# A change to a kernel

A Trainium2 kernel in raw Bass. Each change is traced through the code before it is run; then its result is given, and at the end why.

## The inputs

From the reference program:

~~~python
D_MODEL = 2048
BATCH = 1
SEQ = 512
DEPTH = 1
DEC_BATCH = 1
DEC_SEQ = 64
PAST_LEN = 512
CHUNK = 64
LEFT_CHUNKS = 8
ATT_WINDOW = LEFT_CHUNKS * CHUNK
BAND = ATT_WINDOW + CHUNK
D_ATT = D_MODEL // 2
D_SSM = D_MODEL - D_ATT
HEAD_DIM = 64
N_ATT_HEADS = D_ATT // HEAD_DIM
REL_CLIP = 2 * CHUNK
SSM_GROUP = 16
N_SSM_GROUPS = D_SSM // SSM_GROUP
SSM_STATE = 64
PEER_HEADS = 8
PEER_TOPK = 16
N_KEYS = 128
N_EXPERTS = N_KEYS * N_KEYS
PEER_DKEY = 256
PEER_DHALF = PEER_DKEY // 2
PEER_BLOCK = 128
DN_ALPHA = (2.0 * DEPTH) ** 0.25
DN_BETA = (8.0 * DEPTH) ** -0.25
LN_EPS = 1e-5
RMS_EPS = 1e-6
kernel_name = 'hybrid_stream_encoder_chunkattn_s5_peer_step'
~~~

The reference program's inputs, by name, type and shape:

~~~text
x_prompt: float32 [1, 512, 2048]
x_sample: float32 [1, 64, 2048]
cache_attn_k: float32 [1, 1, 512, 16, 64]
cache_attn_v: float32 [1, 1, 512, 16, 64]
state_ssm_re: float32 [1, 1, 64, 64]
state_ssm_im: float32 [1, 1, 64, 64]
w_in: float32 [1, 2048, 4096]
rel_bias: float32 [1, 16, 257]
norm_attn_g: float32 [1, 1024]
ssm_a_re: float32 [1, 64, 64]
ssm_a_im: float32 [1, 64, 64]
ssm_log_dt: float32 [1, 64]
ssm_b_re: float32 [1, 64, 64, 16]
ssm_b_im: float32 [1, 64, 64, 16]
ssm_c_re: float32 [1, 64, 16, 64]
ssm_c_im: float32 [1, 64, 16, 64]
ssm_d: float32 [1, 64, 16]
ssm_glu_w: float32 [1, 64, 16, 16]
ssm_glu_b: float32 [1, 64, 16]
norm_ssm_g: float32 [1, 1024]
w_out: float32 [1, 2048, 2048]
ln1_g: float32 [1, 2048]
ln1_b: float32 [1, 2048]
peer_wq: float32 [1, 2048, 2048]
peer_keys: float32 [1, 8, 2, 128, 128]
peer_u: float32 [1, 16384, 2048]
peer_v: float32 [1, 16384, 2048]
ln2_g: float32 [1, 2048]
ln2_b: float32 [1, 2048]
~~~

## The kernel

This version passes the check below. Parts that the changes do not touch are left out, as marked.

~~~python
import math
from contextlib import ExitStack
import numpy as np
import concourse.bass as bass
from concourse import mybir
F32 = mybir.dt.float32
U32 = mybir.dt.uint32
ALU = mybir.AluOpType
ACT = mybir.ActivationFunctionType
AX = mybir.AxisListType
P = 128
D = 2048
KT = D // P
TP, TS = 512, 64
T = TP + TS
CH = 64
H, DH = 16, 64
NPAIR = H // 2
REL = 128
EXT = 6 * P
BW = TP + P
GRP, SG, SN = 64, 16, 64
SL = 8
CP, CS = TP // SL, TS // SL
C = CP + CS
GP = GRP // 2
NW = SL + 1
SLOTS = CP + 1 + CS + 1
PH, TOPK, NKEY = 8, 16, 128
KK = PH * TOPK
TILES = [(0, P), (P, P), (2 * P, P), (3 * P, P), (4 * P, TS)]
NT = len(TILES)
STEPS = [KK, KK, KK, KK, KK // 2]
GROUPS = [(0, P), (P, T - P)]
FIRST = 20
DURING = 2 * (NT - 1)
RING = 4
ALPHA = 2.0 ** 0.25
LN_EPS, RMS_EPS = 1e-5, 1e-6
NEG = -1e30
LOWEST = -3.0e38
MAGIC = 12582912.0
C1 = 6.28125
C2 = float(np.float32(2 * math.pi - C1))
C3 = float(np.float32(2 * math.pi - C1 - C2))
PI_IN = 3.1415925
class Chain:
    def __init__(self, eng, sem):
        self.eng, self.sem, self.n = eng, sem, 0
    def __call__(self, ins):
        ins.then_inc(self.sem, 1)
        self.n += 1
        self.eng.wait_ge(self.sem, self.n)
    def zero(self):
        if self.n:
            self.eng.sem_clear(self.sem)
        self.n = 0
def build(nc, a, o):
    ctx = ExitStack()
    with ctx:
        sem = lambda name: ctx.enter_context(nc.semaphore(name))
        arena = ctx.enter_context(nc.sbuf_tensor("arena", [P, 53120], F32))
        bank = [ctx.enter_context(nc.psum_tensor(f"bank{i}", [P, 512], F32)) for i in range(4)]
        acc = ctx.enter_context(nc.psum_tensor("acc", [P, 2048], F32))
        def at(off, n, parts=P):
            return arena[0:parts, off:off + n]
        X, UV, G, Q, K, V, R = 0, 9216, 14336, 18944, 23552, 28160, 32768
        W, TB, Z = 37504, 41600, 45696
# ... lines 69 to 95 left out
        KE = [at(E4 + 256 * j, 256, SG) for j in range(2)]
# ... lines 97 to 111 left out
        Mb = [at(X + 6208 + 1280 * j, 1280).rearrange("p (h c) -> p h c", h=2) for j in range(2)]
        St = [at(TB + 576 * j, 576) for j in range(2)]
        PT = [at(TB + 1152 + 640 * j, 640).rearrange("p (k n) -> p k n", k=5) for j in range(2)]
        GW = at(TB + 2432, 1024).rearrange("p (m n) -> p m n", m=8)
        st = [at(TB + 3456 + 4 * j, 4) for j in range(2)]
        yT = at(R, 8 * T).rearrange("p (m t) -> p m t", m=8)
        yTs = at(R, 8 * T).rearrange("p (m s c) -> p m s c", m=8, s=SL)
        sq = [at(G + 576 * j, T) for j in range(2)]
        gt = [at(G + 1152 + 576 * j, T) for j in range(2)]
        rs = [at(G + 2304 + 576 * j, T) for j in range(2)]
        attT = at(Q, 8 * T).rearrange("p (m t) -> p m t", m=8)
        mixT = at(K, KT * T).rearrange("p (m t) -> p m t", m=KT)
        x1 = at(X, NT * D).rearrange("p (t d) -> p t d", t=NT)
        xin = at(X + 10240, D)
        xhat = at(X + 12288, D)
        lng, lnb = at(G, D), at(G + 2048, D)
        qpT = mixT
        sAll = at(X + 10240, D)
        eq = at(X + 12288, D)
        ur = [at(b, D) for b in (TB, TB + 2048, Q, R)]
        vr = [at(b, D) for b in (W, W + 2048, Q + 2048, R + 2048)]
        F0 = Z + 448
        keysT = at(F0, 2048).rearrange("p (m n) -> p m n", m=16)
        dots, wts = (at(F0 + 2048 + 640 * i, 640) for i in range(2))
        idx = at(F0 + 3328, 640).bitcast(U32)
        F1 = F0 + 3968
        sh, sh2 = at(F1, 256), at(F1 + 256, 256)
        hv = at(F1 + 512, 32)
        hi = at(F1 + 544, 32).bitcast(U32)
        cv = at(F1 + 576, 16)
        ci = at(F1 + 592, 16).bitcast(U32)
        i12 = at(F1 + 608, 256).rearrange("p (c h k) -> p c h k", c=2, h=PH)
        topv = at(F1 + 864, 128).rearrange("p (h k) -> p h k", h=PH)
        topp = at(F1 + 992, 128).bitcast(U32)
        pos2 = at(F1 + 1120, 256)
        row = [at(F1 + 1376 + 128 * i, 128) for i in range(2)]
        hs8 = at(F1 + 1632, 8)
        stage = [at(F1 + 1640 + j, 1).bitcast(U32) for j in range(2 * RING)]
        bns = at(F1 + 1648, 24).rearrange("p (a b) -> p a b", a=4)
        bna = at(F1 + 1672, 2)
# ... lines 152 to 156 left out
        uscr = nc.dram_tensor("u_scratch", [1024, SL, C], F32).ap()
        yscr = nc.dram_tensor("y_scratch", [1024, SL, C], F32).ap()
        kext = nc.dram_tensor("kernel_scratch", [GRP, SG, 15 * SG], F32).ap()
        tscr = nc.dram_tensor("toeplitz_scratch", [GP, P, 2, P], F32).ap()
        cscr = nc.dram_tensor("c_scratch", [GP, P, 2, 2, P], F32).ap()
        escr = nc.dram_tensor("distance_scratch", [H, EXT], F32).ap()
        mscr = nc.dram_tensor("bias_scratch", [H, P, BW], F32).ap()
# ... lines 164 to 198 left out
        ln_in, xt_in, xin_free, mt_done, res_ready, var_ready, sd_ready, nb_ready, xh_ready, x1_ready, x1t_done, x1t_out = (
            sem(n) for n in ("ln_in", "xt_in", "xin_free", "mt_done", "res_ready", "var_ready", "sd_ready",
                             "nb_ready", "xh_ready", "x1_ready", "x1t_done", "x1t_out"))
        keys_in, ln2_in = sem("keys_in"), sem("ln2_in")
        score_done, score_out, score_used = sem("score_done"), sem("score_out"), sem("score_used")
        gx, ge = sem("gate_logits"), sem("gate_exp")
        idx_ready = sem("idx_ready")
        u_got = [sem(f"u_got{j}") for j in range(RING)]
        v_got = [sem(f"v_got{j}") for j in range(RING)]
        u_used, v_used = sem("u_used"), sem("v_used")
        dots_ready, act_ready, wts_ready = sem("dots_ready"), sem("act_ready"), sem("wts_ready")
# ... lines 210 to 213 left out
        NU = 10
        block = ctx.enter_context(nc.Block())
        @block.sync
        def _(sp):
            def slabs(first, count, src=None):
                src = first if src is None else src
                with sp.Fori(0, count // 2) as i:
                    for j in range(2):
                        sp.wait_ge(slab_done, first + 2 * i + j + 1)
                        sp.dma_start(wring[j].rearrange("p k c -> p (k c)"),
                                     a["w"][bass.ds(src + 2 * i + j, 1)].rearrange("a p n -> (a p) n")
                                     ).then_inc(w_in[j], 16)
            sp.wait_ge(bias_done, 1)
            sp.dma_start(xT, a["x_t"].rearrange("(k p) t -> p k t", p=P)).then_inc(x_in, 16)
            slabs(0, 32)
            sp.wait_ge(slab_done, 34)
            sp.wait_ge(mscr_made, 16)
            with sp.Fori(0, NPAIR // 2) as i:
                for b in range(2):
                    sp.wait_ge(pair_done, 2 * i + b + 1)
                    m = 2 * i + b
                    sp.dma_start(cK[b], a["ck"][bass.ds(m, 1)].rearrange("a p n -> (a p) n")).then_inc(a_in[b], 16)
                    sp.dma_start(cV[b].rearrange("p k n -> p (k n)"),
                                 a["cv"][bass.ds(m, 1)].rearrange("a p n -> (a p) n")).then_inc(a_in[b], 16)
                    sp.dma_start(Mb[b], mscr[bass.ds(2 * m, 2)].rearrange("h p c -> p h c")).then_inc(a_in[b], 16)
            slabs(32, 16)
            sp.wait_ge(cat_ready, 2)
            sp.dma_start(lng, a["ln1_g"].partition_broadcast(P)).then_inc(ln_in, 16)
            sp.dma_start(lnb, a["ln1_b"].partition_broadcast(P)).then_inc(ln_in, 16)
            def tokens(t):
                t0, n = TILES[t]
                for r0 in range(0, P, n):
                    sp.dma_start(xin[r0:r0 + n], a["x_tok"][t0:t0 + n, :]).then_inc(xt_in, 16)
            tokens(0)
            slabs(48, 16)
            sp.dma_start(keysT.rearrange("p m n -> p (m n)"), a["keys_t"]).then_inc(keys_in, 16)
            sp.dma_start(ident2, a["ident2"]).then_inc(keys_in, 16)
            slabs(64, 16, src=32)
            sp.wait_ge(score_used, 1)
            for t in range(1, NT):
                sp.wait_ge(xin_free, t)
                tokens(t)
            slabs(80, 16, src=48)
            sp.wait_ge(x1_ready, NT)
            sp.dma_start(lng, a["ln2_g"].partition_broadcast(P)).then_inc(ln2_in, 16)
            sp.dma_start(lnb, a["ln2_b"].partition_broadcast(P)).then_inc(ln2_in, 16)
            for t, (t0, n) in enumerate(TILES):
                sp.wait_ge(y_ready, t + 1)
                sp.dma_start(o["y"][t0:t0 + n, :], x1[0:n, t, :]).then_inc(outs, 16)
            sp.wait_ge(outs, 16 * (NT + 1))
            sp.wait_ge(kv_out, 32)
        @block.gpsimd
        def _(pool):
            link = Chain(pool, pool_chain)
            pool.sem_inc(u_used, RING)
            pool.sem_inc(v_used, RING)
            pool.wait_ge(ext_done, 1)
            pool.dma_start(escr, ext).then_inc(ext_stored, 16)
# ... lines 272 to 274 left out
            pool.wait_ge(ext_stored, 16)
            shifted = bass.AP(tensor=escr.tensor, offset=P - 1, ap=[[EXT, H], [-1, P], [1, BW]])
            pool.dma_start(mscr, shifted).then_inc(mscr_made, 16)
            pool.wait_ge(zeros_stored, 16)
            pool.sem_inc(bias_done, 1)
            link(nc.gpsimd.memset(CAz[0].rearrange("p r g n -> p (r g n)"), 0.0))
            link(nc.gpsimd.memset(CAz[1].rearrange("p r g n -> p (r g n)"), 0.0))
            pool.wait_ge(tables, 1)
            def ca_round(i):
# ... lines 284 to 322 left out
            for b in range(2):
                link(nc.gpsimd.memset(qz[b].rearrange("p h t -> p (h t)"), 0.0))
            link.zero()
            with pool.Fori(0, NPAIR // 2) as i:
                for b in range(2):
                    m = 2 * i + b
                    pool.wait_ge(pair_done, m + 1)
                    for hh in range(2):
                        s = slice(64 * hh, 64 * hh + 64)
                        link(nc.gpsimd.tensor_copy(qz[b][s, hh, :], qkv[s, bass.ds(m * T, T)]))
                    pool.sem_inc(qz_ready, 1)
                    pool.wait_ge(vt_done, m + 1)
                    link(nc.gpsimd.tensor_copy(vs, qkv[:, bass.ds(16 * T + m * T, T)]))
                    pool.sem_inc(vs_ready, 1)
                link.zero()
            pool.wait_ge(y_stored, 16 * SL)
            pool.dma_start(yT, yscr.rearrange("(m p) s c -> p m (s c)", p=P)).then_inc(y_moved, 16)
            link.zero()
            table = {0: a["peer_u"], 1: a["peer_v"]}
            for seg in range(NT + 1):
                if seg < NT:
                    pool.wait_ge(idx_ready, seg + 1)
                if seg == 0:
                    with pool.Fori(0, KK // 2) as i:
                        for j in range(2):
                            pool.wait_ge(u_used, 2 * i + j + RING - 1)
                            link(nc.gpsimd.tensor_copy(stage[j], idx[:, bass.ds(2 * i + j, 1)]))
                            pool.indirect_dma_start(
                                out=ur[j], out_offset=None, in_=table[0],
                                in_offset=bass.IndirectOffsetOnAxis(ap=stage[j], axis=0)).then_inc(u_got[j], 16)
                        link.zero()
                    pool.wait_ge(u_used, KK + RING)
                    continue
                link.zero()
                nu, nv = (STEPS[seg] if seg < NT else 0), (STEPS[seg - 1] if seg else 0)
                turns = max(nu, nv) // 8
                with pool.Fori(0, turns) as i:
                    for j in range(8):
                        for kind, t, per in ((0, seg, nu // turns), (1, seg - 1, nv // turns)):
                            if per == 0 or j * per % 8:
                                continue
                            jj = j * per // 8
                            ring, got, used = ((ur, u_got, u_used), (vr, v_got, v_used))[kind]
                            s = stage[RING * kind + jj % RING]
                            pool.wait_ge(used, t * KK + per * i + jj + 1)
                            link(nc.gpsimd.tensor_copy(s, idx[:, bass.ds(t * KK + per * i + jj, 1)]))
                            pool.indirect_dma_start(
                                out=ring[jj % RING], out_offset=None, in_=table[kind],
                                in_offset=bass.IndirectOffsetOnAxis(ap=s, axis=0)).then_inc(got[jj % RING], 16)
                    link.zero()
        @block.scalar
        def _(act):
            link = Chain(act, act_chain)
            act.sem_inc(slab_out, 2)
            act.sem_inc(pt_out, 2)
            act.sem_inc(gt_ready, 1)
            act.sem_inc(k_out, 1)
            act.sem_inc(s_out, 1)
            act.sem_inc(y_out, 2)
            act.sem_inc(vt_out, 1)
# ... lines 383 to 399 left out
            def product(n, b, dst, perm, scale=1.0):
                act.wait_ge(slab_done, n + 3)
                if perm:
                    nc.scalar.copy(dst[:, :, 0:CP], bank[b][:, :].rearrange("p (c s) -> p s c", s=SL))
                    nc.scalar.copy(dst[:, :, CP:C], bank[2 + b][:, 0:TS].rearrange(
                        "p (c s) -> p s c", s=SL)).then_inc(slab_out, 1)
                else:
                    nc.scalar.activation(dst(0, TP), bank[b][:, :], ACT.Copy, scale=scale)
                    nc.scalar.activation(dst(TP, TS), bank[2 + b][:, 0:TS], ACT.Copy, scale=scale
                                         ).then_inc(slab_out, 1)
# ... lines 410 to 421 left out
            def build_round(i):
                for b in range(2):
# ... lines 424 to 431 left out
                    if not (isinstance(i, int) and i == 0):
                        act.wait_ge(ke_stored[b], 16 * i)
                    nc.scalar.copy(KE[b], acc[0:SG, 0:256]).then_inc(k_out, 1)
                    act.wait_ge(s_done, g + 3)
                    hview = Hs[:, :, bass.ds(g, 1), :].rearrange("p r g c -> p (r g) c")
                    sview = acc[:, 512:512 + 2 * C].rearrange("p (r c) -> p r c", r=2)
                    nc.scalar.copy(hview[:, :, 1:CP + 1], sview[:, :, 0:CP])
                    nc.scalar.copy(hview[:, :, CP + 2:SLOTS], sview[:, :, CP:C]).then_inc(s_out, 1)
                    act.wait_ge(k_out, g + 2)
                    act.dma_start(kext[bass.ds(2 * g, 2)].rearrange("g h n -> h g n")[:, :, 7 * SG:15 * SG],
# ... lines 442 to 458 left out
            def y_load(b, g):
                act.dma_start(Tt[b].rearrange("p g n -> p (g n)"),
                              tscr[g].rearrange("a p g n -> (a p) (g n)")).then_inc(y_in[b], 16)
                act.dma_start(CAy[b].rearrange("p r g n -> p (r g n)"),
                              cscr[g].rearrange("a p r g n -> (a p) (r g n)")).then_inc(y_in[b], 16)
# ... lines 464 to 477 left out
            with act.Fori(0, NPAIR // 2) as i:
                for b in range(2):
                    m = 2 * i + b
                    def exp(u):
                        rows = TS if u % 5 == 4 else P
                        keys = T if u % 5 == 4 else P * (u % 5 + 1)
                        act.wait_ge(mx_ready, m * NU + u + 1)
                        nc.scalar.activation(St[u % 2][0:rows, 0:keys], St[u % 2][0:rows, 0:keys], ACT.Exp,
                                             bias=st[u % 2][0:rows, 1:2], accum_out=st[u % 2][0:rows, 2:3]
                                             ).then_inc(ex_done, 1)
                    act.wait_ge(vt_done, m + 2)
                    act.wait_ge(pair_done, m + 1)
                    nc.scalar.copy(Vs[b][:, 0:4, :].rearrange("p k n -> p (k n)"), acc[:, 1024:1536])
                    nc.scalar.copy(Vs[b][0:TS, 4, :], acc[0:TS, 512:640]).then_inc(vt_out, 1)
                    exp(0)
                    for u in range(NU):
# ... lines 494 to 507 left out
                    nc.scalar.copy(qkv[:, bass.ds(m * T, TP)], acc[:, 1536:2048])
                    nc.scalar.copy(qkv[:, bass.ds(m * T + TP, TS)], bank[3][:, 0:TS]).then_inc(o_out, 1)
            act.wait_ge(consts_in, 16 * 8)
            for m in range(8):
# ... lines 512 to 533 left out
            act.wait_ge(kv_out, 32)
            def mixed(first, group):
                c0, width = GROUPS[group]
                with act.Fori(0, 8) as i:
                    for b in range(2):
                        act.wait_ge(slab_done, first + 2 * i + b + 3)
                        nc.scalar.copy(at(K, KT * T)[:, bass.ds((2 * i + b) * T + c0, width)],
                                       bank[b][:, 0:width]).then_inc(slab_out, 1)
            def ln1(t):
                n = TILES[t][1]
                t0 = TILES[t][0]
                act.wait_ge(var_ready, t + 1)
                nc.scalar.activation(lnr[:, 0:1], bna[:, 1:2], ACT.Sqrt, bias=eps_ln).then_inc(sd_ready, 1)
                act.wait_ge(nb_ready, t + 1)
                nc.scalar.activation(xhat, xhat, ACT.Identity, bias=lnr[:, 1:2], scale=lnr[:, 0:1]).then_inc(xh_ready, 1)
                for c in range(4):
                    act.wait_ge(x1t_done, 4 * t + c + 1)
                    for q in range(4):
                        f = 4 * c + q
                        dst = (attT if f < 8 else yT)[:, f % 8, t0:t0 + n]
                        ins = nc.scalar.copy(dst, bank[c % 2][:, P * q:P * q + n])
                    ins.then_inc(x1t_out, 1)
            def scores(t):
                for c in range(4):
                    act.wait_ge(score_done, 4 * t + c + 1)
                    if t and c == 0:
                        act.wait_ge(score_used, t)
                    ins = nc.scalar.copy(sAll[:, 512 * c:512 * c + 512], bank[c][:, :])
                ins.then_inc(score_out, 1)
            def gates(t):
                act.wait_ge(gx, t + 1)
                nc.scalar.activation(row[0], row[0], ACT.Exp).then_inc(ge, 1)
            def diags(t, k0, k1):
                src = ident if TILES[t][1] == P else ident2
                with act.Fori(k0 // 4, k1 // 4) as i:
                    for j in range(4):
                        act.wait_ge(v_used, t * KK + 4 * i + j + 1)
                        nc.scalar.activation(diag[j], src, ACT.Copy,
                                             scale=wts[:, bass.ds(t * KK + 4 * i + j, 1)]).then_inc(diag_ready, 1)
            mixed(32, 0)
            ln1(0)
            mixed(48, 0)
            scores(0)
            mixed(64, 1)
            gates(0)
            for t in range(1, NT):
                ln1(t)
            mixed(80, 1)
            for seg in range(NT + 1):
                if seg + 1 < NT:
                    scores(seg + 1)
                if seg:
                    act.wait_ge(wts_ready, seg)
                    diags(seg - 1, 0, STEPS[seg - 1] // 2)
                if seg + 1 < NT:
                    gates(seg + 1)
                if seg:
                    diags(seg - 1, STEPS[seg - 1] // 2, STEPS[seg - 1])
                if seg < NT:
                    n = STEPS[seg]
                    act.wait_ge(dots_ready, seg + 1)
                    nc.scalar.activation(row[1][:, 0:n], dots[:, seg * KK:seg * KK + n], ACT.Gelu).then_inc(act_ready, 1)
                if seg:
                    act.wait_ge(var2, seg)
                    nc.scalar.activation(lnr[:, 0:1], bna[:, 1:2], ACT.Sqrt, bias=eps_ln).then_inc(sd2, 1)
                    act.wait_ge(nb2, seg)
                    nc.scalar.activation(x1[:, seg - 1, :], x1[:, seg - 1, :], ACT.Identity, bias=lnr[:, 1:2],
                                         scale=lnr[:, 0:1]).then_inc(xh2, 1)
        @block.vector
        def _(dve):
            link = Chain(dve, dve_chain)
            tt, ts_, stt = nc.vector.tensor_tensor, nc.vector.tensor_scalar, nc.vector.scalar_tensor_tensor
            dve.sem_inc(sc_used, 2)
            nc.vector.memset(zer, 0.0).then_inc(zero_done, 1)
# ... lines 608 to 704 left out
            with dve.Fori(0, NPAIR // 2) as i:
                for b in range(2):
# ... lines 707 to 709 left out
                    def front(u):
# ... lines 711 to 721 left out
                        link(nc.vector.reduce_max(stat[:, 0:1], S[:, 0:keys], AX.X))
                        ts_(stat[:, 1:2], stat[:, 0:1], -1.0, None, ALU.mult).then_inc(mx_ready, 1)
                    def back(u):
                        j = u % 5
                        rows, keys = (P, P * (j + 1)) if j < 4 else (TS, T)
                        S, stat = St[u % 2][0:rows], st[u % 2][0:rows]
                        dve.wait_ge(ex_done, m * NU + u + 1)
                        link(nc.vector.reciprocal(stat[:, 3:4], stat[:, 2:3]))
                        ts_(S[:, 0:keys], S[:, 0:keys], stat[:, 3:4], None, ALU.mult).then_inc(p_ready, 1)
                    front(0)
                    for u in range(NU):
# ... lines 733 to 749 left out
            for n in range(2):
                dve.wait_ge(rt_done, n + 1)
                link(nc.vector.reciprocal(rs[n], rs[n]))
                for m in range(8):
                    if n == 0:
                        ins = stt(attT[:, m, :], attT[:, m, :], gA[:, m:m + 1], rs[0], ALU.mult, ALU.mult)
                    else:
                        tmp = gt[m % 2]
                        link(stt(tmp, yT[:, m, :], gS[:, m:m + 1], rs[1], ALU.mult, ALU.mult))
                        v = tmp.rearrange("p (s c) -> p s c", s=SL)
                        nc.vector.tensor_copy(yT[:, m, 0:TP].rearrange("p (c s) -> p s c", s=SL), v[:, :, 0:CP])
# ... lines 761 to 764 left out
            def norm(xv, var, sd, nb, xh, ready, t):
                for c in range(4):
                    ins = nc.vector.bn_stats(bns[:, c, :], xv[:, 512 * c:512 * c + 512])
                link(ins)
                nc.vector.bn_aggr(bna, bns.rearrange("p a b -> p (a b)")).then_inc(var, 1)
                dve.wait_ge(sd, t + 1)
                link(nc.vector.reciprocal(lnr[:, 0:1], lnr[:, 0:1]))
                stt(lnr[:, 1:2], bna[:, 0:1], -1.0, lnr[:, 0:1], ALU.mult, ALU.mult).then_inc(nb, 1)
                dve.wait_ge(xh, t + 1)
            dve.wait_ge(ln_in, 32)
            def ln1(t):
                n = TILES[t][1]
                dve.wait_ge(xt_in, 16 * (t + 1 if n == P else t + 2))
                dve.wait_ge(mt_done, t + 1)
                ins = stt(xhat, xin, ALPHA, acc[:, :], ALU.mult, ALU.add)
                ins.then_inc(res_ready, 1)
                dve.wait_ge(res_ready, t + 1)
                dve.sem_inc(xin_free, 1)
                norm(xhat, var_ready, sd_ready, nb_ready, xh_ready, x1_ready, t)
                link(tt(xhat, xhat, lng, ALU.mult))
                tt(x1[:, t, :], xhat, lnb, ALU.add).then_inc(x1_ready, 1)
            def head(t, h, first):
                s, s2 = sh, sh2
                link(nc.vector.tensor_copy(s, sAll[:, bass.ds(h * 256, 256)]))
                for c in range(2):
                    v, ix = hv[:, 16 * c:16 * c + 16], hi[:, 16 * c:16 * c + 16]
                    sc_, sc2 = s[:, P * c:P * c + P], s2[:, P * c:P * c + P]
                    top16(v, ix, sc_, sc2)
                cd = cand.rearrange("p (a b) -> p a b", a=TOPK)
                link(tt(cd, hv[:, 0:16].unsqueeze(2).to_broadcast([P, TOPK, TOPK]),
                        hv[:, 16:32].unsqueeze(1).to_broadcast([P, TOPK, TOPK]), ALU.add))
                top16(cv, ci, cand, cand2)
                for c in range(2):
                    link(nc.vector.tensor_copy(i12[:, c, bass.ds(h, 1), :].rearrange("p h k -> p (h k)"),
                                               hi[:, 16 * c:16 * c + 16]))
                link(nc.vector.tensor_copy(topv[:, bass.ds(h, 1), :].rearrange("p h k -> p (h k)"), cv))
                link(nc.vector.tensor_copy(topp[:, bass.ds(h * 16, 16)], ci))
            def top16(v, ix, x, x2):
                link(nc.vector.max(v[:, 0:8], x))
                link(nc.vector.max_index(ix[:, 0:8], v[:, 0:8], x))
                link(nc.vector.match_replace(x2, v[:, 0:8], x, LOWEST))
                link(nc.vector.max(v[:, 8:16], x2))
                link(nc.vector.max_index(ix[:, 8:16], v[:, 8:16], x2))
            HEAD = 1 + 15 + 1 + 4
            def decode(t):
                dve.sem_inc(score_used, 1)
                pu = pos2.bitcast(U32)
                link(nc.vector.tensor_scalar(pu[:, 0:KK], topp, 4, None, ALU.logical_shift_right))
                link(nc.vector.tensor_scalar(pu[:, KK:2 * KK], topp, 15, None, ALU.bitwise_and))
                link(nc.vector.tensor_copy(pos2, pu))
                full = [P, PH, TOPK, TOPK]
                e4 = eq.rearrange("p (h k j) -> p h k j", h=PH, k=TOPK)
                for c in range(2):
                    pc = pos2[:, KK * c:KK * c + KK].rearrange("p (h k) -> p h k", h=PH)
                    link(tt(e4, pc.unsqueeze(3).to_broadcast(full),
                            iota.unsqueeze(1).unsqueeze(1).to_broadcast(full), ALU.is_equal))
                    link(tt(e4, e4, i12[:, c].unsqueeze(2).to_broadcast(full), ALU.mult))
                    link(nc.vector.reduce_sum(row[c], eq.rearrange("p (k j) -> p k j", j=TOPK), AX.X))
                link(stt(idx[:, t * KK:(t + 1) * KK], row[0], float(NKEY), row[1], ALU.mult, ALU.add))
                if STEPS[t] < KK:
                    link(nc.vector.tensor_copy(idx[TS:P, t * KK:t * KK + STEPS[t]],
                                               idx[TS:P, t * KK + STEPS[t]:(t + 1) * KK]))
                dve.sem_inc(idx_ready, 1)
                rv = row[0].rearrange("p (h k) -> p h k", h=PH)
                tt(rv, topv, topv[:, :, 0:1].to_broadcast([P, PH, TOPK]), ALU.subtract).then_inc(gx, 1)
            def gate(t):
                rv = row[0].rearrange("p (h k) -> p h k", h=PH)
                dve.wait_ge(ge, t + 1)
                link(nc.vector.reduce_sum(hs8, rv, AX.X))
                link(nc.vector.reciprocal(hs8, hs8))
                link(tt(wts[:, t * KK:(t + 1) * KK].rearrange("p (h k) -> p h k", h=PH), rv,
                        hs8.unsqueeze(2).to_broadcast([P, PH, TOPK]), ALU.mult))
                if STEPS[t] < KK:
                    link(nc.vector.tensor_copy(wts[TS:P, t * KK:t * KK + STEPS[t]],
                                               wts[TS:P, t * KK + STEPS[t]:(t + 1) * KK]))
            def dot(t, i4, j):
                before = (t - 1) * (KK // RING) + (KK // 2 if j < 2 else 0)
                dve.wait_ge(u_got[j], 16 * (before + i4 + 1))
                stt(ur[j], ur[j], 1.0, x1[:, t, :], ALU.mult, ALU.mult,
                    accum_out=dots[:, bass.ds(t * KK + RING * i4 + j, 1)]).then_inc(u_used, 1)
            def dots0(lo, hi_):
                with dve.Fori(lo // 2, hi_ // 2) as i:
                    two(i)
            def two(i):
                for j in range(2):
                    dve.wait_ge(u_got[j], 16 * (i + 1))
                    stt(ur[j], ur[j], 1.0, x1[:, 0, :], ALU.mult, ALU.mult,
                        accum_out=dots[:, bass.ds(2 * i + j, 1)]).then_inc(u_used, 1)
            ln1(0)
            dve.wait_ge(score_out, 1)
            link.zero()
            with dve.Fori(0, PH) as h:
                head(0, h, True)
                link.zero()
            decode(0)
            dots0(0, FIRST)
            gate(0)
            for t in range(1, NT):
                ln1(t)
                dots0(FIRST + 2 * t - 2, FIRST + 2 * t)
            for seg in range(NT + 1):
                if seg < NT:
                    more = seg + 1 < NT
                    if seg == 0:
                        dots0(FIRST + DURING, KK - 6 * PH)
                    if more:
                        dve.wait_ge(score_out, seg + 2)
                    link.zero()
                    with dve.Fori(0, PH) as h:
                        if more:
                            head(seg + 1, h, False)
                        if seg == 0:
                            for q in range(3):
                                two(KK // 2 - 3 * PH + 3 * h + q)
                        else:
                            for q in range(2):
                                for j in range(RING):
                                    dot(seg, 2 * h + q, j)
                        if more:
                            link.zero()
                    if more:
                        decode(seg + 1)
                        gate(seg + 1)
                    if seg and STEPS[seg] == KK:
                        with dve.Fori(16, 32) as i:
                            for j in range(RING):
                                dot(seg, i, j)
                    n = STEPS[seg]
                    dve.wait_ge(u_used, seg * KK + n + RING)
                    dve.sem_inc(dots_ready, 1)
                    dve.wait_ge(act_ready, seg + 1)
                    wv_ = wts[:, seg * KK:seg * KK + n]
                    link(tt(wv_, wv_, row[1][:, 0:n], ALU.mult))
                    dve.sem_inc(wts_ready, 1)
                if seg:
                    t = seg - 1
                    if t == 0:
                        dve.wait_ge(ln2_in, 32)
                    dve.wait_ge(ffn_done, seg)
                    xv = x1[:, t, :]
                    link(stt(xv, xv, ALPHA, acc[:, :], ALU.mult, ALU.add))
                    dve.sem_inc(ffn_read, 1)
                    norm(xv, var2, sd2, nb2, xh2, y_ready, t)
                    link(tt(xv, xv, lng, ALU.mult))
                    tt(xv, xv, lnb, ALU.add).then_inc(y_ready, 1)
        @block.tensor
        def _(pe):
            mm = nc.tensor.matmul
            def carrier():
                mm(bank[2][:, 400:402], ident, ident[:, 0:2], start=True, stop=True)
            pe.sem_inc(slab_done, 2)
            pe.sem_inc(k_done, 2)
# ... lines 917 to 921 left out
            pe.wait_ge(x_in, 16)
            def gemm(first, count, rhs):
                with pe.Fori(0, count // 2) as i:
                    for b in range(2):
                        pe.wait_ge(w_in[b], 16 * (first // 2 + 1 + i))
                        pe.wait_ge(slab_out, first + 2 * i + b + 1)
                        for k in range(KT):
                            mm(bank[b][:, :], wring[b][:, k, :], rhs(k)[:, 0:TP], start=k == 0, stop=k == KT - 1)
                            ins = mm(bank[2 + b][:, 0:TS], wring[b][:, k, :], rhs(k)[:, TP:T],
                                     start=k == 0, stop=k == KT - 1)
                        ins.then_inc(slab_done, 1)
# ... lines 933 to 980 left out
                    def score(u):
                        hh, j = divmod(u, 5)
                        pe.wait_ge(sc_used, m * NU + u + 1)
                        if j < 4:
                            ins = mm(bank[u % 2][:, 0:P * (j + 1)], qz[b][:, hh, P * j:P * j + P], kT(P * (j + 1)),
                                     start=True, stop=True)
                        else:
                            mm(bank[u % 2][0:TS, :], qz[b][:, hh, TP:T], cK[b], start=True, stop=True)
                            ins = mm(bank[2][0:TS, 0:TS], qz[b][:, hh, TP:T], kTs, start=True, stop=True)
                        ins.then_inc(sc_done, 1)
# ... lines 991 to 1034 left out
            for m in range(8):
# ... lines 1036 to 1039 left out
                mm(bank[2 + m % 2][:, 0:TS], GW[:, m, :], yT[:, m, TP:T],
                   start=True, stop=True).then_inc(gate_done, 1)
            pe.wait_ge(sig_done, 8)
            for n in range(16):
# ... lines 1044 to 1052 left out
            cat = lambda k: (attT if k < 8 else yT)[:, k % 8, :]
            def mixed(first, group):
                c0, width = GROUPS[group]
                with pe.Fori(0, 8) as i:
                    for b in range(2):
                        pe.wait_ge(w_in[b], 16 * (first // 2 + 1 + i))
                        pe.wait_ge(slab_out, first + 2 * i + b + 1)
                        for k in range(KT):
                            ins = mm(bank[b][:, 0:width], wring[b][:, k, :], cat(k)[:, c0:c0 + width],
                                     start=k == 0, stop=k == KT - 1)
                        ins.then_inc(slab_done, 1)
            def ln1(t):
                t0, n = TILES[t]
                if t:
                    pe.wait_ge(res_ready, t)
                for f in range(KT):
                    ins = nc.tensor.transpose(acc[0:n, P * f:P * f + P], mixT[:, f, t0:t0 + n], ident)
                    if n < P:
                        ins = mm(acc[n:P, P * f:P * f + P], mixT[:, f, t0:t0 + n], ident, start=True, stop=True)
                ins.then_inc(mt_done, 1)
                pe.wait_ge(x1_ready, t + 1)
                for c in range(4):
                    if 4 * t + c >= 2:
                        pe.wait_ge(x1t_out, 4 * t + c - 1)
                    for q in range(4):
                        f = 4 * c + q
                        ins = nc.tensor.transpose(bank[c % 2][:, P * q:P * q + P], x1[:, t, P * f:P * f + P], ident)
                    ins.then_inc(x1t_done, 1)
            def scores(t):
                t0, n = TILES[t]
                if t:
                    pe.wait_ge(score_out, t)
                for c in range(4):
                    for q in range(4):
                        for r0 in range(0, P, n):
                            ins = mm(bank[c][r0:r0 + n, P * q:P * q + P], qpT[:, 4 * c + q, t0:t0 + n],
                                     keysT[:, 4 * c + q, :], start=True, stop=True)
                    ins.then_inc(score_done, 1)
# ... lines 1091 to 1097 left out
            scores(0)
            pe.wait_ge(score_out, 1)
            mixed(64, 1)
            pe.wait_ge(slab_out, 82)
            for t in range(1, NT):
                ln1(t)
            pe.wait_ge(x1t_out, 4 * NT)
            mixed(80, 1)
            pe.wait_ge(slab_out, 98)
            for seg in range(NT + 1):
                if seg + 1 < NT:
                    scores(seg + 1)
                if seg:
                    t = seg - 1
                    turns = STEPS[t] // RING
                    if t:
                        pe.wait_ge(ffn_read, t)
                    def step(i, j, first, final):
                        k = t * KK + RING * i + j
                        pe.wait_ge(diag_ready, k + 1)
                        pe.wait_ge(v_got[j], 16 * (t * (KK // RING) + i + 1))
                        for c in range(4):
                            ins = mm(acc[:, 512 * c:512 * c + 512], diag[j], vr[j][:, 512 * c:512 * c + 512],
                                     start=first, stop=final)
                        ins.then_inc(v_used, 1)
                    for j in range(RING):
                        step(0, j, j == 0, False)
# ... lines 1125 to 1127 left out
                    for j in range(RING):
                        step(turns - 1, j, False, j == RING - 1)
                    pe.wait_ge(v_used, t * KK + STEPS[t] + RING)
                    pe.sem_inc(ffn_done, 1)
_INS = ["x_t", "x_tok", "w", "a_re", "a_im", "log_dt", "h0_re", "h0_im", "b_re", "b_im", "c_re", "c_im",
        "rel_bias", "ident", "block", "iota", "ssm_d", "glu_b", "g_attn", "g_ssm", "glu_w", "ck", "cv",
        "ln1_g", "ln1_b", "ln2_g", "ln2_b", "ident2", "keys_t", "peer_u", "peer_v"]
_OUTS = {"y": (T, D), "k_t": (1024, T), "v_t": (1024, T), "h": (P, 128)}
def _layouts(i):
# ... lines 1137 to 1143 left out
    return {
# ... lines 1145 to 1152 left out
        "ident": np.eye(P, dtype=np.float32), "ident2": np.tile(np.eye(TS, dtype=np.float32), (2, 2)),
# ... lines 1154 to 1164 left out
def kernel(**inputs):
# ... lines 1166 to 1170 left out
    for name in _INS:
        x = np.ascontiguousarray(laid[name])
        arrays[f"in_{name}"] = x
        a[name] = nc.dram_tensor(f"in_{name}", x.shape, mybir.dt.from_np(x.dtype), kind="ExternalInput").ap()
    for name, shape in _OUTS.items():
        o[name] = nc.dram_tensor(f"out_{name}", shape, F32, kind="ExternalOutput").ap()
    build(nc, a, o)
    got = run_bass_kernel_spmd(nc, [arrays], core_ids=[0]).results[0]
# ... lines 1179 to 1186 left out
~~~

## The check

Each version is built for the chip and then run in the instruction-level simulator with its race detector on. The run must end, and the outputs must be finite and agree with the reference within bounds. A version can fail by a data race, a semaphore race, a deadlock, NaN or inf, wrong values, a read of memory that it has not written, or a refusal by the build. The simulator fills memory that was never written with NaN and refuses most reads of bytes that still belong to an earlier tile. The race detector takes semaphore waits and drains, with what follows from them, as order. Queue order serves between TensorE's matmuls and transposes, except in the row-tile case below; on another engine it does not order a compute instruction's write after an earlier compute instruction's read, whatever the distance. It also counts as data races, when nothing orders them, two engines on one PSUM bank and 32-partition quadrant, reads included; two matmuls from different row tiles of one tiling mode into one bank and quadrant; and two Pool instructions in which different Q7 cores both read or both write the same 16 partitions, the cores being counted from each operand's start partition. A wait on an engine's compute instruction covers its earlier compute instructions. Most reads of SBUF or PSUM bytes last written under another tensor's name are refused, padding included.

## Change 1, to the kernel above

~~~diff
--- before.py
+++ after.py
@@ -32,8 +32,9 @@
 NT = len(TILES)
 STEPS = [KK, KK, KK, KK, KK // 2]
 GROUPS = [(0, P), (P, T - P)]
-FIRST = 20
+FIRST = 28
 DURING = 2 * (NT - 1)
+LEAD = 24
 RING = 4
 ALPHA = 2.0 ** 0.25
 LN_EPS, RMS_EPS = 1e-5, 1e-6
@@ -126,9 +127,9 @@
         xhat = at(X + 12288, D)
         lng, lnb = at(G, D), at(G + 2048, D)
         qpT = mixT
-        sAll = at(X + 10240, D)
-        eq = at(X + 12288, D)
-        ur = [at(b, D) for b in (TB, TB + 2048, Q, R)]
+        scored = lambda t: at(Q if t else X + 10240, D)
+        onehot = lambda t: at(R if t else X + 12288, D)
+        ur = [at(b, D) for b in (TB, TB + 2048, X + 10240, X + 12288)]
         vr = [at(b, D) for b in (W, W + 2048, Q + 2048, R + 2048)]
         F0 = Z + 448
         keysT = at(F0, 2048).rearrange("p (m n) -> p m n", m=16)
@@ -249,7 +250,7 @@
             sp.dma_start(keysT.rearrange("p m n -> p (m n)"), a["keys_t"]).then_inc(keys_in, 16)
             sp.dma_start(ident2, a["ident2"]).then_inc(keys_in, 16)
             slabs(64, 16, src=32)
-            sp.wait_ge(score_used, 1)
+            sp.wait_ge(u_used, FIRST + RING)
             for t in range(1, NT):
                 sp.wait_ge(xin_free, t)
                 tokens(t)
@@ -339,37 +340,54 @@
             pool.dma_start(yT, yscr.rearrange("(m p) s c -> p m (s c)", p=P)).then_inc(y_moved, 16)
             link.zero()
             table = {0: a["peer_u"], 1: a["peer_v"]}
-            for seg in range(NT + 1):
-                if seg < NT:
-                    pool.wait_ge(idx_ready, seg + 1)
-                if seg == 0:
-                    with pool.Fori(0, KK // 2) as i:
-                        for j in range(2):
-                            pool.wait_ge(u_used, 2 * i + j + RING - 1)
-                            link(nc.gpsimd.tensor_copy(stage[j], idx[:, bass.ds(2 * i + j, 1)]))
-                            pool.indirect_dma_start(
-                                out=ur[j], out_offset=None, in_=table[0],
-                                in_offset=bass.IndirectOffsetOnAxis(ap=stage[j], axis=0)).then_inc(u_got[j], 16)
-                        link.zero()
-                    pool.wait_ge(u_used, KK + RING)
-                    continue
-                link.zero()
-                nu, nv = (STEPS[seg] if seg < NT else 0), (STEPS[seg - 1] if seg else 0)
+            def fetch(kind, t, step, slot):
+                ring, got = ((ur, u_got), (vr, v_got))[kind]
+                s = stage[RING * kind + slot]
+                link(nc.gpsimd.tensor_copy(s, idx[:, bass.ds(t * KK + step, 1)]))
+                pool.indirect_dma_start(
+                    out=ring[slot], out_offset=None, in_=table[kind],
+                    in_offset=bass.IndirectOffsetOnAxis(ap=s, axis=0)).then_inc(got[slot], 16)
+            def rows_of(tu, u0, nu, tv, v0, nv):
                 turns = max(nu, nv) // 8
                 with pool.Fori(0, turns) as i:
                     for j in range(8):
-                        for kind, t, per in ((0, seg, nu // turns), (1, seg - 1, nv // turns)):
+                        for kind, t, s0, per in ((0, tu, u0, nu // turns), (1, tv, v0, nv // turns)):
                             if per == 0 or j * per % 8:
                                 continue
                             jj = j * per // 8
-                            ring, got, used = ((ur, u_got, u_used), (vr, v_got, v_used))[kind]
-                            s = stage[RING * kind + jj % RING]
-                            pool.wait_ge(used, t * KK + per * i + jj + 1)
-                            link(nc.gpsimd.tensor_copy(s, idx[:, bass.ds(t * KK + per * i + jj, 1)]))
-                            pool.indirect_dma_start(
-                                out=ring[jj % RING], out_offset=None, in_=table[kind],
-                                in_offset=bass.IndirectOffsetOnAxis(ap=s, axis=0)).then_inc(got[jj % RING], 16)
+                            pool.wait_ge((u_used, v_used)[kind], t * KK + s0 + per * i + jj + 1)
+                            fetch(kind, t, s0 + per * i + jj, jj % RING)
                     link.zero()
+            pool.wait_ge(idx_ready, 1)
+            rows_of(0, 0, FIRST - FIRST % 8, 0, 0, 0)
+            for j in range(FIRST % 8):
+                s0 = FIRST - FIRST % 8 + j
+                pool.wait_ge(u_used, s0 + 1)
+                fetch(0, 0, s0, j)
+            link.zero()
+            pool.wait_ge(u_used, FIRST + RING)
+            with pool.Fori(0, DURING // 2) as i:
+                for j in range(2):
+                    pool.wait_ge(u_used, FIRST + 2 * i + j + RING - 1)
+                    fetch(0, 0, FIRST + 2 * i + j, j)
+                link.zero()
+            pool.wait_ge(x1_ready, NT)
+            pool.wait_ge(u_used, FIRST + DURING + RING)
+            with pool.Fori(0, (KK - FIRST - DURING) // RING) as i:
+                for j in range(RING):
+                    step = FIRST + DURING + RING * i + j
+                    pool.wait_ge(u_used, step + 1)
+                    fetch(0, 0, step, j)
+                link.zero()
+            pool.wait_ge(score_out, 2)
+            rows_of(0, 0, 0, 0, 0, LEAD)
+            pool.wait_ge(idx_ready, 2)
+            rows_of(1, 0, KK - LEAD, 0, LEAD, KK - LEAD)
+            rows_of(1, KK - LEAD, LEAD, 0, 0, 0)
+            for seg in range(2, NT + 1):
+                if seg < NT:
+                    pool.wait_ge(idx_ready, seg + 1)
+                rows_of(seg, 0, STEPS[seg] if seg < NT else 0, seg - 1, 0, STEPS[seg - 1])
         @block.scalar
         def _(act):
             link = Chain(act, act_chain)
@@ -558,7 +576,7 @@
                     act.wait_ge(score_done, 4 * t + c + 1)
                     if t and c == 0:
                         act.wait_ge(score_used, t)
-                    ins = nc.scalar.copy(sAll[:, 512 * c:512 * c + 512], bank[c][:, :])
+                    ins = nc.scalar.copy(scored(t)[:, 512 * c:512 * c + 512], bank[c][:, :])
                 ins.then_inc(score_out, 1)
             def gates(t):
                 act.wait_ge(gx, t + 1)
@@ -579,16 +597,23 @@
             for t in range(1, NT):
                 ln1(t)
             mixed(80, 1)
+            scores(1)
             for seg in range(NT + 1):
-                if seg + 1 < NT:
+                if seg:
+                    act.wait_ge(wts_ready, seg)
+                first = LEAD if seg == 1 else 0
+                half = STEPS[seg - 1] // 2 + (LEAD + 8 if seg == 1 else 0)
+                if seg == 1:
+                    diags(0, 0, LEAD)
+                    gates(1)
+                if seg and seg + 1 < NT:
                     scores(seg + 1)
                 if seg:
-                    act.wait_ge(wts_ready, seg)
-                    diags(seg - 1, 0, STEPS[seg - 1] // 2)
-                if seg + 1 < NT:
+                    diags(seg - 1, first, half)
+                if seg and seg + 1 < NT:
                     gates(seg + 1)
                 if seg:
-                    diags(seg - 1, STEPS[seg - 1] // 2, STEPS[seg - 1])
+                    diags(seg - 1, half, STEPS[seg - 1])
                 if seg < NT:
                     n = STEPS[seg]
                     act.wait_ge(dots_ready, seg + 1)
@@ -783,9 +808,9 @@
                 norm(xhat, var_ready, sd_ready, nb_ready, xh_ready, x1_ready, t)
                 link(tt(xhat, xhat, lng, ALU.mult))
                 tt(x1[:, t, :], xhat, lnb, ALU.add).then_inc(x1_ready, 1)
-            def head(t, h, first):
+            def head(t, h):
                 s, s2 = sh, sh2
-                link(nc.vector.tensor_copy(s, sAll[:, bass.ds(h * 256, 256)]))
+                link(nc.vector.tensor_copy(s, scored(t)[:, bass.ds(h * 256, 256)]))
                 for c in range(2):
                     v, ix = hv[:, 16 * c:16 * c + 16], hi[:, 16 * c:16 * c + 16]
                     sc_, sc2 = s[:, P * c:P * c + P], s2[:, P * c:P * c + P]
@@ -813,6 +838,7 @@
                 link(nc.vector.tensor_scalar(pu[:, KK:2 * KK], topp, 15, None, ALU.bitwise_and))
                 link(nc.vector.tensor_copy(pos2, pu))
                 full = [P, PH, TOPK, TOPK]
+                eq = onehot(t)
                 e4 = eq.rearrange("p (h k j) -> p h k j", h=PH, k=TOPK)
                 for c in range(2):
                     pc = pos2[:, KK * c:KK * c + KK].rearrange("p (h k) -> p h k", h=PH)
@@ -838,57 +864,60 @@
                     link(nc.vector.tensor_copy(wts[TS:P, t * KK:t * KK + STEPS[t]],
                                                wts[TS:P, t * KK + STEPS[t]:(t + 1) * KK]))
             def dot(t, i4, j):
-                before = (t - 1) * (KK // RING) + (KK // 2 if j < 2 else 0)
+                before = t * (KK // RING) + (DURING // 4 if j < 2 else -(DURING // 4))
                 dve.wait_ge(u_got[j], 16 * (before + i4 + 1))
                 stt(ur[j], ur[j], 1.0, x1[:, t, :], ALU.mult, ALU.mult,
                     accum_out=dots[:, bass.ds(t * KK + RING * i4 + j, 1)]).then_inc(u_used, 1)
-            def dots0(lo, hi_):
-                with dve.Fori(lo // 2, hi_ // 2) as i:
-                    two(i)
-            def two(i):
-                for j in range(2):
-                    dve.wait_ge(u_got[j], 16 * (i + 1))
-                    stt(ur[j], ur[j], 1.0, x1[:, 0, :], ALU.mult, ALU.mult,
-                        accum_out=dots[:, bass.ds(2 * i + j, 1)]).then_inc(u_used, 1)
+            def dots0(lo, hi_, slots):
+                with dve.Fori(0, (hi_ - lo) // slots) as i:
+                    for j in range(slots):
+                        step = lo + slots * i + j
+                        if slots == 2:
+                            count = FIRST // RING + (lo - FIRST) // 2 + i + 1
+                        elif lo:
+                            count = FIRST // RING + (DURING // 2 if j < 2 else 0) + i + 1
+                        else:
+                            count = i + 1
+                        dve.wait_ge(u_got[j], 16 * count)
+                        stt(ur[j], ur[j], 1.0, x1[:, 0, :], ALU.mult, ALU.mult,
+                            accum_out=dots[:, bass.ds(step, 1)]).then_inc(u_used, 1)
             ln1(0)
             dve.wait_ge(score_out, 1)
             link.zero()
             with dve.Fori(0, PH) as h:
-                head(0, h, True)
+                head(0, h)
                 link.zero()
             decode(0)
-            dots0(0, FIRST)
+            dots0(0, FIRST, RING)
             gate(0)
+            dve.wait_ge(u_used, FIRST + RING)
             for t in range(1, NT):
                 ln1(t)
-                dots0(FIRST + 2 * t - 2, FIRST + 2 * t)
+                dots0(FIRST + 2 * t - 2, FIRST + 2 * t, 2)
             for seg in range(NT + 1):
                 if seg < NT:
                     more = seg + 1 < NT
+                    link.zero()
                     if seg == 0:
-                        dots0(FIRST + DURING, KK - 6 * PH)
-                    if more:
-                        dve.wait_ge(score_out, seg + 2)
-                    link.zero()
-                    with dve.Fori(0, PH) as h:
+                        dots0(FIRST + DURING, KK, RING)
+                    else:
                         if more:
-                            head(seg + 1, h, False)
-                        if seg == 0:
-                            for q in range(3):
-                                two(KK // 2 - 3 * PH + 3 * h + q)
-                        else:
+                            dve.wait_ge(score_out, seg + 2)
+                        with dve.Fori(0, PH) as h:
+                            if more:
+                                head(seg + 1, h)
                             for q in range(2):
                                 for j in range(RING):
                                     dot(seg, 2 * h + q, j)
+                            if more:
+                                link.zero()
                         if more:
-                            link.zero()
-                    if more:
-                        decode(seg + 1)
-                        gate(seg + 1)
-                    if seg and STEPS[seg] == KK:
-                        with dve.Fori(16, 32) as i:
-                            for j in range(RING):
-                                dot(seg, i, j)
+                            decode(seg + 1)
+                            gate(seg + 1)
+                        if STEPS[seg] == KK:
+                            with dve.Fori(16, 32) as i:
+                                for j in range(RING):
+                                    dot(seg, i, j)
                     n = STEPS[seg]
                     dve.wait_ge(u_used, seg * KK + n + RING)
                     dve.sem_inc(dots_ready, 1)
@@ -896,6 +925,14 @@
                     wv_ = wts[:, seg * KK:seg * KK + n]
                     link(tt(wv_, wv_, row[1][:, 0:n], ALU.mult))
                     dve.sem_inc(wts_ready, 1)
+                    if seg == 0:
+                        dve.wait_ge(score_out, 2)
+                        link.zero()
+                        with dve.Fori(0, PH) as h:
+                            head(1, h)
+                            link.zero()
+                        decode(1)
+                        gate(1)
                 if seg:
                     t = seg - 1
                     if t == 0:
~~~

### Trace

1. The hunks in order.
- Constants: `FIRST` 28, `LEAD` 24; `DURING` stays 8.
- Buffers: `scored(t)` is X+10240 or Q, `onehot(t)` is X+12288 or R, and `ur[2]`, `ur[3]` move to X+10240 and X+12288.
- SP: token loads wait for `u_used` 32.
- Pool: the row fetches are rewritten as `fetch` and `rows_of`, with new waits on `x1_ready` and `score_out`.
- ScalarE: `scored(t)`, an early `scores(1)`, and `diags` and `gates` resplit by `LEAD`.
- VectorE: `head`, `onehot`, the counts in `dot` and `dots0`, a wait on `u_used` 32, and head 1 moved after `wts_ready`.

2. Space. X+10240 to X+14336 ends exactly at G=14336, and x1 ends at X+10240. `scored` fills Q to Q+2048 and `vr[2]` begins at Q+2048; `onehot` and `vr[3]` meet likewise at R+2048. No overlap. Lines 152 to 156 (`cand`, `diag`, `lnr`) are left out. The printed names end near Z+6090=51786 of 53120, and nothing is guessed about the rest.

3. First fetches. `rows_of(0, 0, 24, 0, 0, 0)` gives 3 turns, with per 8 for u and 0 for v. Step s waits for `u_used` s+1: four initial counts plus s-3 dots, so step s-4 has left the slot. Steps 24 to 27 follow in slots 0 to 3 with waits 25 to 28. VectorE's `dots0(0, 28, 4)` runs 7 turns with count i+1. These agree.

4. Does step 2 overwrite scores still being read, or step 3 the one-hot buffer? Pool first waits for `idx_ready` 1. VectorE raises it after the linked head copies and the linked `reduce_sum`. The earlier x1 addition that reads xhat is covered through `x1_ready`, PE and `score_out` 1. Closed.

5. Slots 2 and 3 against xin and xhat. SP waits for `u_used` 32, which is 28 dots finished, before `tokens(1)`. VectorE executes `dve.wait_ge(u_used, FIRST + RING)` before `ln1(1)` writes xhat. Going back, Pool waits for `x1_ready` 5 before step 38. That covers the last xin read and, by the handshakes, ScalarE's xhat write and the token DMAs. Both directions are ordered.

6. Could SP's new wait deadlock? It stands after `slabs(64, 16, src=32)`, so slabs 64 to 79 are already issued. The 28 dots need only `idx_ready` 1 and Pool. `gate(0)` needs ScalarE's `gates(0)`, which follows `mixed(64, 1)`, whose slabs are issued. No cycle.

7. Middle phase, slots 0 and 1. Step 28+k waits for 31+k, so step 26+k is done. Pool has already waited for 32, which covers steps 24 and 25. VectorE's count is 8 for steps 28 and 29 and 11 for steps 34 and 35; the slot totals are 7+1 and 7+4. Then step 36 has count 7+4+1=12 in slot 0, and step 38 has 7+1=8 in slot 2. The 23 turns end at 34 in slots 0 and 1, and 30 in slots 2 and 3. `dot` uses `t * 32` plus or minus 2, so tile 1 begins at 35 and 31. All match.

8. Stage cells and the chain. A stage cell is rewritten only after the dot (for v, the PE step) of its slot, hence after that DMA landed. The Trainium skill's DMA page says that only the full increment of 16 shows that the data has landed; each slot has its own semaphore with one load outstanding. Every Pool loop body begins and ends with `link.n` 0. On VectorE, `link.zero()` precedes each head loop, and `dots0` makes no link.

9. Moved buffers at Q and R. PE reads them as `cat` in `mixed(80, 1)`. PE's `scores(1)` comes after that, and ScalarE copies only after `score_done` 5. `onehot(1)` comes after `score_out` 2. The v lead waits for `score_out` 2, so the GEMM is over when W, Q+2048 and R+2048 are filled. `scores(2)` overwrites Q after `score_used` 2, which follows the linked head 1 copies. On banks 0 to 3, PE's `scores(2)` waits for `score_out` 2. Ordered.

10. Row buffers. Gelu for tile 0 writes `row[1]` after `dots_ready` 1. VectorE's linked `wts` product reads it before `decode(1)` rewrites it. `gates(1)` waits for `gx` 2. No unordered pair.

11. Tile 0's lead. Pool fetches v 0 to 23 before it waits for `idx_ready` 2. ScalarE runs `diags(0, 0, 24)`, then `gates(1)`. VectorE's `gate(1)` waits for `ge` 2, but `decode(1)` has already raised `idx_ready` and `gx`. PE's earlier `scores(2)` needs only `score_out` 2. This stretch ends.

12. Is there a cycle in segment 1? VectorE does 64 dots of tile 1 beside head 2, then `gate(2)` waits for `ge` 3. ScalarE gives that only after `diags(0, 24, 96)`. Pool alternates u s with v 24+s. After 64 dots `u_used` is 128+64+4=196, so u 67 (wait 196) goes out and u 68 blocks. Hence v goes as far as 91. Diag 95 waits for `v_used` 96, which is four plus the 92 steps 0 to 91. That is met exactly, so `gates(2)` runs and u 68 follows. The margin is zero, but the count closes.

13. Remainder. `rows_of(1, 0, 104, 0, 24, 104)` has 13 turns with per 8 and ends at u 103 and v 127. The next call fetches u 104 to 127. In segments 2 and 3 the halves are 64: diag 63 needs v 59, while v 67 can be fetched before the stall. Segment 4 has nu per 4, so even j give jj 0 to 3; segment 5 has v only, 8 turns. `dots_ready` at `u_used` 132 and 260 follows all the dots.

14. ScalarE now waits for `wts_ready` before `scores(seg + 1)`. For segment 2, VectorE raises `wts_ready` 2 before its final norm and before it waits for `score_out` 4. PE's `scores(3)` needs only `score_out` 3. No circular wait.

15. New operands: copies on SBUF and PSUM by ScalarE, SBUF to SBUF on Pool, indirect DMA from Pool. None gives Pool a PSUM operand, which the Trainium skill's PSUM page forbids.

16. No fault is left in the printed lines. The riskiest access is the reuse of X+10240 by rows and tokens, closed by the `u_used` 32 and `x1_ready` 5 waits. The tightest wait is diag 95 at 96, which step 91 meets. The forecast is a pass.

Verdict before the run: it passes the check (chance of passing: 86 in 100).

### Result

The version passed the check.

## Why change 1 passed

A near version deadlocked:

~~~text
DeadlockException: Deadlock detected!
simulate(): machine quiescent with 6 timeline(s) still parked — deadlock:
  Core 0: PL waits for PE, PE waits for ACT, ACT waits for DVE, DVE waits for PL.
  The program has branches, so an instruction said to be still to come may never run.
  Core 0: PL is stuck at I-7735 (FusedRegOps, just before kernel.py:346): v_used (Sem201) is 68 and must be >= 69. PE I-7160 (Matmult, kernel.py:1156) adds 1 on each pass of its loop, and PE is stuck in that loop at I-8065; 55 more instructions would add to it.
[cut]
~~~

From that version to this one:

~~~diff
--- before.py
+++ after.py
@@ -603,4 +603,5 @@
                     act.wait_ge(wts_ready, seg)
                 first = LEAD if seg == 1 else 0
+                half = STEPS[seg - 1] // 2 + (LEAD + 8 if seg == 1 else 0)
                 if seg == 1:
                     diags(0, 0, LEAD)
@@ -609,9 +610,9 @@
                     scores(seg + 1)
                 if seg:
-                    diags(seg - 1, first, STEPS[seg - 1] // 2)
+                    diags(seg - 1, first, half)
                 if seg and seg + 1 < NT:
                     gates(seg + 1)
                 if seg:
-                    diags(seg - 1, STEPS[seg - 1] // 2, STEPS[seg - 1])
+                    diags(seg - 1, half, STEPS[seg - 1])
                 if seg < NT:
                     n = STEPS[seg]
~~~

The easiest place to break is the ring of waits in segment 1. `gate(2)` on VectorE needs `gates(2)` on ScalarE, which needs `gx` 3, raised only after 64 dots of tile 1. Pool feeds those dots through `rows_of(1, 0, KK - LEAD, 0, LEAD, KK - LEAD)`, which issues u step s and then v step 24+s, so u 63 follows v 86. That v waits for `v_used` 87, four initial counts plus 83 PE steps, so at least 83 diagonals must precede `gates(2)`.

The line `half = STEPS[seg - 1] // 2 + (LEAD + 8 if seg == 1 else 0)` gives 96. It is not too many: the 64 dots bring `u_used` to 196, so Pool goes through u 67 and v 91, and diag 95 waits for 96 = 4 + 92, met exactly.

The near version placed `gates(2)` after 64 diagonals. PE stops at `v_used` 4 + 64 = 68, and v 68 needs 69: the message's "is 68 and must be >= 69". That v pairs with u 44, so VectorE gets 45 of its 64 dots. The printed cycle, Pool to PE to ScalarE to VectorE to Pool, is this ring. The rule, that a wait holds its queue until its count arrives, is shown by the code and the message.

On a chip. No chip run of this version is shown, and a pass in the simulator leaves that open.

The trace in hindsight. The forecast was right. Step 12 decided it: it ran this ring and found 196, u 67, v 91 and `v_used` 96, all confirmed on recount. It checked that 96 diagonals are not too many; the near version's run shows the other side, that 64 are too few, which the trace did not work out though its counts imply it. 

The pass settles, for the simulator, the doubt over the zero margin in step 12 and the circular waits asked about in steps 6, 11 and 14. Step 2 left `cand`, `diag` and `lnr` open because their lines are left out. Step 12 also relies on PE's middle steps, whose lines are partly left out, without saying so.

To carry over. When one queue feeds two rings in lockstep and one ring gets a head start, recount how many consumer steps must come before any wait that depends on the other ring, and check both bounds: enough to release the last needed fetch, and no more than the fetches issued can serve.
